# A change to a kernel

A Trainium2 kernel in raw Bass. Each change is traced through the code before it is run; then its result is given, and at the end why.

## The inputs

From the reference program:

~~~python
D_MODEL = 1024
BATCH = 1
SEQ = 512
DEPTH = 2
N_MIXERS = 4
HEAD_DIM = 64
ROPE_THETA = 500000.0
ROT_DIM = HEAD_DIM // 4
Q_BLOCK = 128
A_HEADS = 16
A_KV_HEADS = 4
A_WINDOW = 128
B_HEADS = 16
B_Q_RANK = 384
B_KV_RANK = 256
B_NOPE = 64
B_ROPE = 32
B_V = 64
C_HEADS = 16
C_KV_HEADS = 4
C_CMP_LEN = 32
C_CMP_STRIDE = 16
C_CMP_HIDDEN = 128
C_SEL_LEN = 64
C_N_SEL = 16
C_WINDOW = 512
D_HEADS = 8
D_SUB = 64
M_GROUPS = 4
M_PER_GROUP = 8
M_EXPERTS = M_GROUPS * M_PER_GROUP
M_TOPK = 2
M_HIDDEN = 512
LN_EPS = 1e-5
RMS_EPS = 1e-6
D_MIX = D_MODEL
N_GROUPS = 4
GROUP_WIDTH = D_MIX // N_GROUPS
N_HEADS_GROUP = GROUP_WIDTH // HEAD_DIM
CONF_KERNEL = 31
SHORT_KERNEL = 3
FFN_KERNEL = 3
D_FF = 2816
BLOCK_Q = 128
RET_CHUNK = 128
ROPE_BASE = 10000.0
NORM_EPS = 1e-6
N_IN_SLICES = 12
D_IN = N_IN_SLICES * GROUP_WIDTH
_drawn_inputs = setup_inputs
def setup_inputs(seed=0):
    out = dict(first_inputs(seed))
    for name, value in second_inputs(seed + 1).items():
        if name != "x":
            out[name + "_2"] = value
    return out
def setup_inputs(seed=0):
    import zlib
    import numpy as np
    out = dict(_drawn_inputs(seed))
    spreads = {}
    factors = {'b_q_norm': 7.01, 'b_kv_norm': 3.987, 'conf_dw_b_2': 2.848, 'conf_ln_b_2': 5.999}
    for name, (base, spread) in spreads.items():
        noise = np.random.default_rng([zlib.crc32(name.encode()), seed]).standard_normal(out[name].shape)
        drawn = base * np.exp(spread * noise) if base else spread * noise
        out[name] = jnp.asarray(drawn.astype(out[name].dtype))
    for name, factor in factors.items():
        out[name] = (out[name] * factor).astype(out[name].dtype)
    return out
~~~

## The kernel

This version passes the check below. Parts that the changes do not touch are left out, as marked.

~~~python
import math
from contextlib import ExitStack
import numpy as np
import concourse.bass as bass
from concourse import mybir
F32, BF16, I32, U32 = mybir.dt.float32, mybir.dt.bfloat16, mybir.dt.int32, mybir.dt.uint32
F32R = mybir.dt.float32r
ALU = mybir.AluOpType
ACT = mybir.ActivationFunctionType
AX = mybir.AxisListType
P = 128
SEQ = 512
D = 1024
NT = SEQ // P
ND = D // P
HD = 64
NEG = -1.0e30
DEPTH = 2
# ... lines 19 to 21 left out
B_HEADS, B_QR, B_KVR, B_NOPE, B_ROPE, B_V = 16, 384, 256, 64, 32, 64
GROUPS, PER_GROUP, TOPK, HIDDEN = 4, 8, 2, 512
# ... lines 24 to 31 left out
GW = 256
# ... lines 33 to 60 left out
    for st in starts:
# ... lines 62 to 92 left out
class Stage:
# ... lines 94 to 98 left out
    def sb(self, name, shape, dt=F32):
        return self.ctx.enter_context(self.nc.sbuf_tensor(f"{self.name}_{name}", shape, dt))
# ... lines 101 to 115 left out
class Core:
    def __init__(self, nc, a, out):
        self.nc, self.a, self.out, self.stale = nc, a, out, []
        self.resid = nc.alloc_sbuf_tensor("resid", [P, NT, D], F32)
# ... lines 120 to 124 left out
        self.ps = nc.alloc_psum_tensor("ps", [P, 8, 512], F32)
    def attention_buffers(self, st):
        self.hT, self.ring = st.sb("hT", [P, ND, SEQ]), st.sb("ring", [P, 6, 2048])
    def clear_stale(self, eng):
# ... lines 129 to 141 stand in the diff
                    pool.sem_clear(s)
            @block.vector
            def _(dve):
                for s in sems[third:2 * third]:
                    dve.sem_clear(s)
            @block.scalar
            def _(act):
                for s in sems[2 * third:]:
                    act.sem_clear(s)
        self.free_stale()
    def free_stale(self):
        for st in self.stale:
# ... lines 154 to 158 left out
    def ident(self):
# ... lines 160 to 166 left out
        self.hi, self.lo = st.sb(name + "_hi", shape, F32R), st.sb(name + "_lo", shape, F32R)
# ... lines 168 to 186 left out
class Routing:
    def __init__(self, st, plan, hT, in_blk_kb, in_slot_kb, le_kb, first_kb, then_kb):
        self.hT = hT
# ... lines 190 to 262 left out
    def lay(self, k, dve, link, r):
# ... lines 264 to 291 left out
        for c in range(TOPK):
            own = x.in_blk[:, 4 * c:4 * c + 4, 0, :]
# ... lines 294 to 312 left out
class AfterMix:
    def __init__(self, st, plan, name, gain_kb, small_kb):
        self.gain, self.shift = plan.put(name + "gain", gain_kb, [P, D]), plan.put(name + "shift", gain_kb + 4, [P, D])
        self.stats, self.mv, self.lnv, self.rs, self.eps = plan.row(small_kb, [
            (name + n, shape, F32) for n, shape in (("stats", [P, NT, 2, 6]), ("mv", [P, NT, 2]), ("lnv", [P, NT]), ("rs", [P, NT]), ("eps", [P, 1]))])
        (self.gain_in, self.out_made, self.evacuated, self.counted, self.var_ready, self.logged, self.rooted, self.gained, self.normed) = (
            st.sem(name + n) for n in ("gain_in", "out_made", "evacuated", "counted", "var_ready", "logged", "rooted", "gained", "normed_x"))
    def load_gains(self, k, sp, layer, n):
        sp.dma_start(self.gain[:, :], k.a["ln_g"][layer, n:n + 1, :].to_broadcast([P, D])).then_inc(self.gain_in, 16)
        sp.dma_start(self.shift[:, :], k.a["ln_b"][layer, n:n + 1, :].to_broadcast([P, D])).then_inc(self.gain_in, 16)
    def add(self, k, dve, t, half, bank):
        n = 2 * t + half
        part = k.resid[:, t, half * 512:(half + 1) * 512]
        dve.wait_ge(self.out_made, n + 1)
        dve.scalar_tensor_tensor(part, part, ALPHA, k.ps[:, bank, :], ALU.mult, ALU.add).then_inc(self.evacuated, 1)
        dve.wait_ge(self.evacuated, n + 1)
        dve.bn_stats(self.stats[:, t, half, :], part).then_inc(self.counted, 1)
        if half:
            dve.wait_ge(self.counted, n + 1)
            dve.bn_aggr(self.mv[:, t, :], self.stats[:, t, :, :]).then_inc(self.var_ready, 1)
    def stats_of_sum(self, k, dve, t):
        for half in range(2):
# ... lines 335 to 350 left out
    def finish(self, k, dve, t):
        x = k.resid[:, t, :]
        dve.wait_ge(self.rooted, t + 1)
        dve.wait_ge(self.gained, t + 1)
        dve.scalar_tensor_tensor(x, x, self.rs[:, t:t + 1], self.shift[:, :], ALU.mult, ALU.add).then_inc(self.normed, 1)
# ... lines 356 to 363 left out
class Collect:
    def __init__(self, st, plan, rows_kb, diag_kb, before):
        self.before = before
# ... lines 367 to 370 left out
    def load(self, sp, t):
        src = self.before.y_dram.rearrange("(c t p h) d -> t p c (h d)", c=TOPK, p=P, h=2)[t]
        sp.dma_start(self.rows[t][:, :, :], src).then_inc(self.y_in[t], 16)
    def diagonals(self, k, act):
        for t in range(NT):
# ... lines 376 to 385 stand in the diff
        for half in range(2):
            for c in range(TOPK):
                ins = pe.matmul(k.ps[:, 2 * t + half, :], self.diag[:, c, t, :], self.rows[t][:, c, half * 512:(half + 1) * 512], start=False, stop=c == TOPK - 1)
        ins.then_inc(self.collected, 1)
def take_turned(k, copy, eng, rt, t, half):
    eng.wait_ge(rt.turned, 2 * t + half + 1)
    copy(rt.hT[:, 4 * half:4 * half + 4, t * P:(t + 1) * P], k.ps[:, 4 + half, :].rearrange("p (j c) -> p j c", j=4)).then_inc(rt.taken, 1)
# ... lines 393 to 395 left out
def window_layer(k, base, layer, r, weights):
    st = Stage(k.nc, "win")
    plan = Plan(k, "win", base)
    x = plan.split("x", 0, 16, [P, ND, SEQ])
    ring = [plan.split(f"w{n}", 32 + 16 * n, 40 + 16 * n, [P, 2048]) for n in range(3)]
    second_out = plan.split("w_o2", 16, 24, [P, 2048])
    raw = plan.put("raw", 80, [P, 2, 2048])
# ... lines 403 to 410 left out
     expd, normed, turned, turned_kept, mixed, o_hi, o_lo, cleared, chain) = (st.sem(n) for n in (
        "ident_in", "cst_in", "tab_in", "sink_in", "cast", "x_turned", "x_hi", "x_lo", "hi_made", "lo_made", "proj", "v_kept", "bare_kept",
        "rotated", "placed", "scored", "maxed", "expd", "normed", "turned", "turned_kept", "mixed", "o_hi", "o_lo", "cleared", "chain"))
    x_in, loaded = [st.sem(f"x{t}") for t in range(NT)], [st.sem(f"loaded{n}") for n in range(2)]
    a = k.a
    K, V, Q, O = 0, 1, 2, 6
# ... lines 417 to 422 left out
    cols = lambda t: slice(t * P, (t + 1) * P)
# ... lines 424 to 430 left out
    with k.nc.Block() as block:
        @block.sync
        def _(sp):
            def load(p):
                if p >= 2:
                    sp.wait_ge(lo_made, p - 1)
                dst = raw[:, p % 2, :]
# ... lines 438 to 486 left out
        def _(pool):
            pool.memset(am.eps[:, :], LN_EPS).then_inc(cleared, 1)
            pool.wait_ge(cleared, 1)
        @block.tensor
        def _(pe):
# ... lines 492 to 673 left out
            def high(p):
                free = {3: 2, 4: 6, 5: 8, 6: 10, 7: 12, 8: 14, 9: 14}
                if p in free:
                    act.wait_ge(proj, free[p])
                act.wait_ge(loaded[p % 2], loads_of(p))
                act.activation(laid(p, pieces[p][0][:, :]), as_read(p), ACT.Copy).then_inc(hi_made, 1)
# ... lines 680 to 776 left out
        def _(dve):
            link = Link(dve, chain)
            def split_low(t):
                dve.wait_ge(x_hi, t + 1)
                dve.tensor_tensor(x[1][:, :, cols(t)], by_column(t), x[0][:, :, cols(t)].bitcast(F32), ALU.subtract).then_inc(x_lo, 1)
            def low(p):
                dve.wait_ge(hi_made, p + 1)
                hi, lo = pieces[p]
                dve.tensor_tensor(laid(p, lo[:, :]), as_read(p), laid(p, hi[:, :].bitcast(F32)), ALU.subtract).then_inc(lo_made, 1)
            def rope(q):
                dve.wait_ge(bare_kept, q + 1)
                rope_tile(k, dve, link, bare[:, q % 2, :], k.ps[:, 6 if q < 2 else 3, :], tables, tmp, (rotated, q + 1))
                dst = kT[:, q, :] if q < 2 else qT[:, q - 2, :]
# ... lines 790 to 890 left out
class Routes:
    def __init__(self, nc, name):
        self.weight = nc.alloc_sbuf_tensor(f"{name}_weight", [P, TOPK, NT], F32)
        self.take = nc.alloc_sbuf_tensor(f"{name}_take", [P, COLS], I32)
# ... lines 895 to 900 stand in the diff
class ExpertWeights:
    def __init__(self, k, st):
        self.k = k
        more = st.sb("weights", [P, WEIGHT_SETS - 1, 6, 2048])
        sets = [k.ring[:, :, :]] + [more[:, s] for s in range(WEIGHT_SETS - 1)]
        self.gate_up = [[w[:, 2 * m:2 * m + 2, :].rearrange("p s (j c) -> p (s j) c", c=HIDDEN) for m in range(2)] for w in sets]
        self.down = [w[:, 4:6, :].rearrange("p s (j c) -> p (s j) c", c=D) for w in sets]
        self.loaded = [[st.sem(f"loaded{s}_{c}") for c in range(6)] for s in range(WEIGHT_SETS)]
        self.used = [[st.sem(f"used{s}_{c}") for c in range(6)] for s in range(WEIGHT_SETS)]
    def load(self, sp, layer, s, e, before, chunks=range(6)):
# ... lines 911 to 918 left out
        for c in range(2):
# ... lines 920 to 922 left out
            sp.dma_start(self.down[s][:, 2 * c:2 * c + 2, :].rearrange("p j c -> p (j c)"),
                         a["moe_w_down"][layer, e, c * 256:(c + 1) * 256, :].rearrange("(p j) c -> p (j c)", j=2)).then_inc(self.loaded[s][4 + c], 16)
    def clear(self, eng):
        for sems in self.loaded + self.used:
            for s in sems:
                eng.sem_clear(s)
def for_each_block(eng, n, body):
# ... lines 930 to 932 left out
    for s in range(LAST_SET):
# ... lines 934 to 940 stand in the diff
    take, put = st.sb("take", [SLOTS, 1], I32), st.sb("put", [P, 1], I32)
    (take_set, put_set, rows_turned, xsT_kept, silued, hid_kept, hid_turned, hidT_kept, ys_kept, tick_sp, tick_pool, tick_pe, cleared, grown) = (
        st.sem(n) for n in ("take_set", "put_set", "rows_turned", "xsT_kept", "silued", "hid_kept", "hid_turned", "hidT_kept",
                            "ys_kept", "tick_sp", "tick_pool", "tick_pe", "cleared", "grown"))
# ... lines 945 to 947 left out
    loaded, used = weights.loaded, weights.used
    count = dict(min_val=1, max_val=MAX_BLOCKS - EXPERTS + 1)
    with k.nc.Block() as block:
        @block.sync
        def _(sp):
            n = sp.value_load(r.blocks[0:1, 0:1], **count)
            def free(s, times):
                return lambda c: wait_then_tick(sp, used[s][c], times, tick_sp)
            with sp.Fori(1, TURNS) as i:
                for s in range(WEIGHT_SETS):
                    weights.load(sp, layer, s, i * WEIGHT_SETS + s, free(s, i))
            for s in range(LAST_SET):
                weights.load(sp, layer, s, TURNS * WEIGHT_SETS + s, free(s, TURNS))
# ... lines 961 to 966 stand in the diff
                pool.tensor_copy(take[:, :], r.take[0:SLOTS, bass.ds(b, 1)]).then_inc(take_set, 1)
# ... lines 968 to 990 left out
        def _(pe):
# ... lines 992 to 1030 left out
        def _(act):
            n = act.value_load(r.blocks[0:1, 0:1], **count)
            k.clear_stale(act)
            def body(s, times, b):
                act.wait_ge(used[s][1], times + 1)
                act.activation(silu[:, :], k.ps[:, 2, 0:256], ACT.Silu).then_inc(silued, 1)
                act.wait_ge(ys_out, b * 16)
                act.wait_ge(used[s][5], times + 1)
                act.activation(ys[:, :], k.ps[:, 4, :], ACT.Copy).then_inc(ys_kept, 1)
            for_each_block(act, n, body)
        @block.vector
        def _(dve):
# ... lines 1043 to 1047 left out
            for t in range(NT):
                dve.tensor_scalar(k.resid[:, t, :], k.resid[:, t, :], ALPHA, None, ALU.mult).then_inc(grown, 1)
# ... lines 1050 to 1056 left out
                dve.wait_ge(rows_turned, b + 2)
                dve.tensor_copy(xsT[:, :, :], k.ps[:, 0, :].rearrange("p (j s) -> p j s", j=ND)).then_inc(xsT_kept, 1)
# ... lines 1059 to 1064 stand in the diff
    plan = Plan(k, "lat", base)
    x = plan.split("x", 0, 16, [P, ND, SEQ])
    downs = [plan.split("d0", 32, 40, [P, 2048]), plan.split("d1", 48, 56, [P, 2048]), plan.split("d2", 64, 69, [P, 1280])]
    raw = plan.put("raw", 80, [P, 2, 2048])
    cl = Collect(st, plan, (112, 120, 128, 136), 96, before)
# ... lines 1070 to 1080 left out
    hT = plan.put("hT", 96, [P, ND, SEQ])
    cm = AfterMix(st, plan, "c", 170, 180.75)
# ... lines 1083 to 1085 left out
    (tab_in, small_in, fresh, cleared, hi_made, lo_made, x_turned, x_hi, x_lo, down, c_kept, squared, summed, logged, rooted, scaled, c_hi, c_lo,
     up, bare_kept, rotated, placed, kr_made, q_kept, k_kept, v_kept, scored, maxed, expd, normed, turned, turned_kept, mixed, o_hi, o_lo, chain) = (
        st.sem(n) for n in (
            "tab_in", "small_in", "fresh", "cleared", "hi_made", "lo_made", "x_turned", "x_hi", "x_lo", "down", "c_kept", "squared", "summed",
            "logged", "rooted", "scaled", "c_hi", "c_lo", "up", "bare_kept", "rotated", "placed", "kr_made", "q_kept", "k_kept", "v_kept", "scored",
            "maxed", "expd", "normed", "turned", "turned_kept", "mixed", "o_hi", "o_lo", "chain"))
    loaded = [st.sem(f"loaded{n}") for n in range(2)]
# ... lines 1093 to 1099 stand in the diff
    down_rows = lambda m: P if m < 5 else B_ROPE
    tile_banks = lambda t: k.ps[:, 2 * t:2 * t + 2, :].rearrange("p b c -> p (b c)")
    by_column = lambda t: tile_banks(t).rearrange("p (j c) -> p j c", j=ND)
    cols = lambda t: slice(t * P, (t + 1) * P)
# ... lines 1104 to 1129 left out
            eng.wait_ge({"qn": q_kept, "kn": k_kept, "v": v_kept}[kind], m + 1)
    with k.nc.Block() as block:
# ... lines 1132 to 1143 stand in the diff
                    src = a["b_w_ukv"][0, (p - UKV) * P:(p - UKV + 1) * P, :]
                else:
                    src = a["b_w_o"][0, (p - O) * 2 * P:(p - O + 1) * 2 * P, :].rearrange("(j p) c -> p j c", p=P)
                    dst = dst.rearrange("p (j c) -> p j c", j=2)
                sp.dma_start(dst, src).then_inc(loaded[p % 2], 16)
            def keep_rows(t):
                sp.wait_ge(am.normed, t + 1)
                sp.dma_start(r.x_dram[t * P:(t + 1) * P, :], k.resid[:, t, :]).then_inc(rt.x_out, 16)
# ... lines 1152 to 1161 stand in the diff
            rt.load_router(k, sp, layer)
            load(2)
            load(3)
            sp.wait_ge(down, 2)
# ... lines 1166 to 1184 left out
        def _(pool):
            pool.memset(cm.eps[:, :], LN_EPS).then_inc(cleared, 1)
            pool.memset(rms_eps[:, :], RMS_EPS).then_inc(cleared, 1)
            pool.memset(am.eps[:, :], LN_EPS).then_inc(cleared, 1)
            k.clear_stale(pool)
            weights.clear(pool)
            pool.sem_inc(fresh, 1)
            pool.wait_ge(cleared, 3)
        @block.tensor
        def _(pe):
# ... lines 1195 to 1199 left out
            def down_tile(m, part):
                p = m // 2
                pe.wait_ge(lo_made, done_of(p))
                hi, lo = [y[:, 0:size(p)].rearrange("p (j c) -> p j c", j=ND) for y in downs[p]]
                at = m * P - cuts[p]
                for j in range(ND):
                    ins = split_matmul(pe, k.ps[0:down_rows(m), m, part], [y[:, j, at:at + down_rows(m)] for y in (hi, lo)], [y[:, j, part] for y in x],
                                       j == 0, j == ND - 1)
                return ins
# ... lines 1209 to 1284 left out
            def out_part(t, e):
# ... lines 1286 to 1295 left out
                for j in range(2 * (e % 4), 2 * (e % 4) + 2):
                    if t == 0 and half == 0 and j % 2 == 0:
                        pe.wait_ge(lo_made, done_of(O + j // 2))
                    ins = split_matmul(pe, k.ps[:, out_bank(t, half), :], [y[:, j, cols(t % 2)] for y in o],
# ... lines 1300 to 1323 stand in the diff
            add_squares(4)
# ... lines 1325 to 1369 left out
        def _(act):
            def split_high(t):
                act.wait_ge(x_turned, t + 1)
                act.activation(x[0][:, :, cols(t)], by_column(t), ACT.Copy).then_inc(x_hi, 1)
            def high(p):
                if p in (UQ, UQ + 1, UQ + 2):
                    act.wait_ge(cl.collected, NT)
                elif p == UKV:
                    act.wait_ge(down, 6)
                elif p in (O, O + 1):
                    act.wait_ge(kr_made, 4)
# ... lines 1381 to 1388 stand in the diff
                else:
                    act.activation(whole(p, 0), src, ACT.Copy).then_inc(hi_made, 1)
            def keep_down(m):
                n = down_rows(m)
                act.wait_ge(down, m + 1)
                act.activation(c_raw[0:n, m, :], k.ps[0:n, m, :], ACT.Copy).then_inc(c_kept, 1)
# ... lines 1395 to 1405 left out
            def latent_high(m):
                act.wait_ge(scaled, m + 1)
                dst = c_q[0][:, m, :] if m < 3 else c_kv[0][:, m - 3, :]
                act.activation(dst, c_raw[:, m, :], ACT.Copy).then_inc(c_hi, 1)
            def keep_up(i):
                kind, m = kinds[i]
                act.wait_ge(up, i + 1)
                src = k.ps[:, up_bank(i), :]
# ... lines 1414 to 1431 left out
            def keep_turned(u):
                n = units[u][0]
                for second in range(2 if n >= 2 else 1):
                    nk = min(2, n + 1 - 2 * second)
                    act.wait_ge(turned, turns_to(u) + second + 1)
                    if u and not second:
                        act.wait_ge(mixed, u)
                    act.activation(probsT[:, 2 * second:2 * second + nk, :], k.ps[:, 4:4 + nk, :], ACT.Copy).then_inc(turned_kept, 1)
            def out_high(u):
                n, g = units[u]
                act.wait_ge(mixed, u + 1)
# ... lines 1443 to 1456 stand in the diff
            cm.root(act, 3)
# ... lines 1458 to 1512 left out
        def _(dve):
            link = Link(dve, chain)
            def stats(t):
                dve.wait_ge(cl.collected, t + 1)
                cm.stats_of_sum(k, dve, t)
            def split_low(t):
                dve.wait_ge(x_hi, t + 1)
# ... lines 1520 to 1526 stand in the diff
                else:
                    dve.tensor_tensor(whole(p, 1), src, whole(p, 0).bitcast(F32), ALU.subtract).then_inc(lo_made, 1)
# ... lines 1529 to 1532 left out
            def latent_low(m):
                hi, lo = [(y[:, m, :] if m < 3 else None) for y in c_q] if m < 3 else [y[:, m - 3, :] for y in c_kv]
                dve.wait_ge(c_hi, m + 1)
                dve.tensor_tensor(lo, c_raw[:, m, :], hi.bitcast(F32), ALU.subtract).then_inc(c_lo, 1)
# ... lines 1537 to 1556 left out
            def norms(u):
# ... lines 1558 to 1562 left out
                ins.then_inc(normed, 1)
            def out_low(u):
                n, g = units[u]
# ... lines 1566 to 1571 stand in the diff
            stats(1)
# ... lines 1573 to 1583 stand in the diff
            split_low(2)
            cm.finish(k, dve, 3)
            split_low(3)
# ... lines 1587 to 1631 left out
SLICES = (1, 0, 2, 3, 4, 5, 6, 7, 8, 10, 11, 9)
# ... lines 1633 to 1646 left out
class Rounds:
    def __init__(self, st, name, mix, norm):
        self.mix, self.norm = mix, norm
        self.squared, self.rooted, self.added, self.scaled, self.turned, self.h_hi, self.h_lo = (
            st.sem(f"{name}_{n}") for n in ("squared", "rooted", "added", "scaled", "turned", "h_hi", "h_lo"))
        self.step = mix + norm
class Signals:
    def __init__(self, st, l):
        (self.proj, self.kept, self.zeroed, self.tables_in, self.decay_in, self.scored, self.z_kept, self.z_exp, self.ln_done, self.sp_done,
         self.tri_made, self.subbed, self.sb_done, self.sb_mixed, self.y_high, self.y_low, self.spun, self.placed, self.ret_made, self.ret_done,
         self.ret_mixed, self.ro_kept, self.tapped, self.conv_done, self.stat, self.centred, self.squares, self.logs, self.rsd, self.silu_done,
         self.y_made) = (st.sem(f"{n}{l}") for n in (
            "proj", "kept", "zeroed", "tables_in", "decay_in", "scored", "z_kept", "z_exp", "ln_done", "sp_done",
            "tri_made", "subbed", "sb_done", "sb_mixed", "y_high", "y_low", "spun", "placed", "ret_made", "ret_done",
            "ret_mixed", "ro_kept", "tapped", "conv_done", "stat", "centred", "squares", "logs", "rsd", "silu_done", "y_made"))
# ... lines 1662 to 1667 stand in the diff
    ss, sd, rs = (st.sb(n, [P, 5, 2, NT]) for n in ("ss", "sd", "rs"))
    h, w = Split(st, "h", [P, ND, SEQ]), Split(st, "w", [P, 2, 2048])
    raw = st.sb("raw", [P, 2, 2048])
    plan = Plan(k, "l", k.nc.sbuf_base)
    z = [plan.put(f"z{n}", 5 * n, [P, TRI]) for n in range(2)]
    ln1 = [plan.put(f"ln{n}", 10 + 5 * n, [P, TRI]) for n in range(2)]
    wr = [plan.put(f"wr{n}", (10, 15, 0, 5)[n], [P, TRI]) for n in range(4)]
    tables, tmp, decay = plan.put("tables", 20, [P, 2, SEQ]), plan.put("tmp", 24, [P, 2, SEQ]), plan.put("decay", 28, [P, RET_HEADS, SEQ])
    vt = plan.put("vt", 36, [P, 2, NT, GW])
# ... lines 1677 to 1686 left out
    first = [plan.split(f"first{n}", 8 + 8 * n, 52 + 8 * n, [P, 2048]) for n in range(2)]
# ... lines 1688 to 1697 left out
    rows = plan.put("rows", 32, [P, DEPTH, 3, P])
    cl = Collect(st, plan, (36, 44, 68, 76), 24, before)
# ... lines 1700 to 1709 stand in the diff
    ring += [tuple(y[:, :] for y in x) for x in outs] + in_w
    ring += [ring[AT_OUT], tuple(y[:, :] for y in second_up)] + [in_w[n % 2] for n in range(2, 2 * STEPS)]
    ring += [(in_w + in_h)[d % 4] for d in range(STEPS - 1)] + [tuple(y[:, :] for y in last_down)]
    views = lambda n, j: [x.rearrange("p (j c) -> p j c", j=j) for x in ring[n]]
    loaded, hi_made, lo_made = [st.sem(f"loaded{n}") for n in range(2)], st.sem("hi_made"), st.sem("lo_made")
    rows_in, par_turned, par_kept, first_gain, end_gain_in, chain, stored, cleared = (
        st.sem(n) for n in ("rows_in", "par_turned", "par_kept", "first_gain", "end_gain_in", "chain", "stored", "cleared"))
    sig = [Signals(st, l) for l in range(DEPTH)]
    opening = Rounds(st, "open", False, True)
# ... lines 1719 to 1722 left out
    before_layer = lambda l: ending[l - 1] if l else opening
    n_par = (88, 74, 62)
    a = k.a
# ... lines 1726 to 1738 stand in the diff
            return a["ffn_up_2"][l].rearrange("(j p) (g i c) -> g i p j c", p=P, g=2, c=GW)[(n - AT_UP) % 2, (n - AT_UP) // 2], ND
        return a["ffn_down_2"][l].rearrange("(i j p) c -> i p j c", p=P, j=2)[n - AT_DOWN], 2
    with k.nc.Block() as block:
        @block.sync
        def _(sp):
# ... lines 1744 to 1756 stand in the diff
                sources = [
# ... lines 1758 to 1762 left out
                for s, at, src in sources:
                    sp.dma_start(rows[at:at + src.shape[0], l, s, :], src).then_inc(rows_in, 16)
# ... lines 1765 to 1786 left out
        def _(pool):
            pool.memset(eps[:, :], RMS_EPS).then_inc(cleared, 1)
            pool.memset(ln_eps[:, :], LN_EPS).then_inc(cleared, 1)
            pool.wait_ge(cleared, 2)
            for l in range(DEPTH):
                zeroed = sig[l].zeroed
                pool.wait_ge(sig[l].proj, DONE[CONV])
                pool.memset(glu[:, :, 0:CONF_K - 1], 0.0).then_inc(zeroed, 1)
                pool.wait_ge(zeroed, 1)
                pool.memset(sch[:, :, 0:2], 0.0).then_inc(zeroed, 1)
                pool.wait_ge(zeroed, 2)
        @block.tensor
        def _(pe):
# ... lines 1800 to 1806 left out
            def unit(l, u, cols=slice(0, SEQ)):
                s, i = UNITS[u]
                whi, wlo = views(s, ND)
                for j in range(ND):
                    x = (h.hi[:, j, :], h.lo[:, j, :])
                    if s in (SBV, RV):
                        ins = split_matmul(pe, k.ps[:, unit_bank(u), 0:GW], [y[:, i * P:(i + 1) * P] for y in x], (whi[:, j, :], wlo[:, j, :]), j == 0, j == ND - 1)
                    else:
                        ins = split_matmul(pe, k.ps[:, unit_bank(u), cols], [y[:, j, i * P:(i + 1) * P] for y in (whi, wlo)], [y[:, cols] for y in x],
                                           j == 0, j == ND - 1)
                return ins
# ... lines 1818 to 1824 left out
            def in_halves(l, g, one, piece, made, turns=((), (), (3,), ())):
                pe.wait_ge(g.h_lo, 2)
                for q in range(4):
                    if q % 2 == 0:
                        ready(l, piece + q // 2)
                    one(q, slice(0, 2 * P))
                    for t in turns[q]:
                        turn(g, t)
                pe.wait_ge(g.h_lo, NT)
                for q in range(4):
                    one(q, slice(2 * P, SEQ)).then_inc(made, 1)
# ... lines 1836 to 2012 left out
            def feed_forward(l):
# ... lines 2014 to 2022 left out
                def down(d, t):
# ... lines 2024 to 2053 left out
            def turn_parameters():
                pe.wait_ge(rows_in, DEPTH * 11 * 16)
                for l in range(DEPTH):
# ... lines 2057 to 2069 stand in the diff
                project_out(l)
                feed_forward(l)
        @block.scalar
        def _(act):
            def high(l, n):
# ... lines 2075 to 2092 left out
                elif n >= AT_OUT + 2:
                    act.wait_ge(x.proj, DONE[SCH + n - AT_OUT - 2])
                elif n >= AT_OUT:
                    act.wait_ge(x.ret_mixed, 2)
                elif n >= 4:
                    act.wait_ge(x.proj, DONE[n - 2])
                elif n >= 2:
                    if l:
                        act.wait_ge(sig[l - 1].down_made, NT)
# ... lines 2102 to 2109 stand in the diff
                act.activation(sd[:, r, n, t:t + 1], ss[:, r, n, t:t + 1], ACT.Sqrt, scale=1.0 / D, bias=eps[:, 0:1]).then_inc(g.rooted, 1)
            def finish(g, t, made):
                junk, r = xn_of(g)[t % 2], index_of(g)
                if t >= 2:
                    act.wait_ge(g.turned if g.norm else g.added, t - 1)
                if g.mix:
                    act.wait_ge(made, t + 1)
                    act.activation(junk[:, :], tile_banks(t), ACT.Square, accum_out=ss[:, r, 0, t:t + 1]).then_inc(g.squared, 1)
                    root(g, 0, t)
                if g.norm:
                    act.wait_ge(g.added if g.mix else cm.normed, t + 1)
                    act.activation(junk[:, :], k.resid[:, t, :], ACT.Square, accum_out=ss[:, r, g.mix, t:t + 1]).then_inc(g.squared, 1)
                    root(g, int(g.mix), t)
# ... lines 2123 to 2134 left out
            def mixer(l):
# ... lines 2136 to 2155 left out
                def weights(hd):
# ... lines 2157 to 2256 left out
            def feed_forward(l):
                x = sig[l]
                for i in range(STEPS):
# ... lines 2260 to 2272 left out
                    for m in range(2):
                        act.wait_ge(x.product, 2 * i + m + 1)
                        act.activation(act_t[0][:, 2 * i + m, :], conv_of(m), ACT.Copy).then_inc(x.act_hi, 1)
                for d in range(2, STEPS):
                    high(l, AT_DOWN + d)
            def keep_parameters():
                for l in range(DEPTH):
                    act.wait_ge(par_turned, l + 1)
                    for s in range(3):
                        ins = act.activation(par[:, l, s, 0:n_par[s]], k.ps[:, 6 + l, s * P:s * P + n_par[s]], ACT.Copy)
                    ins.then_inc(par_kept, 1)
            def deviation(t):
# ... lines 2285 to 2304 stand in the diff
                mixer(l)
# ... lines 2306 to 2317 left out
        def _(dve):
            link = Link(dve, chain)
            def low(l, n):
# ... lines 2321 to 2327 stand in the diff
                link(dve.reciprocal(rs[:, r, n, t:t + 1], sd[:, r, n, t:t + 1]))
            def finish(g, t):
                r, xn = index_of(g), xn_of(g)[t % 2]
                if g.mix:
                    inverse_root(g, 0, t)
                    link(dve.scalar_tensor_tensor(xn[:, :], tile_banks(t), rs[:, r, 0, t:t + 1], gains_of(g)[0][:, :], ALU.mult, ALU.mult))
                    dve.tensor_tensor(k.resid[:, t, :], k.resid[:, t, :], xn[:, :], ALU.add).then_inc(g.added, 1)
                    dve.wait_ge(g.added, t + 1)
                if g.norm:
                    inverse_root(g, int(g.mix), t)
                    dve.scalar_tensor_tensor(xn[:, :], k.resid[:, t, :], rs[:, r, int(g.mix), t:t + 1], gains_of(g)[1][:, :], ALU.mult, ALU.mult).then_inc(g.scaled, 1)
            def split_low(g, t):
                dve.wait_ge(g.h_hi, t + 1)
                dve.tensor_tensor(tile_cols(h.lo, t), by_column(t), tile_cols(h.hi, t).bitcast(F32), ALU.subtract).then_inc(g.h_lo, 1)
# ... lines 2342 to 2350 left out
            def mixer(l):
# ... lines 2352 to 2366 left out
                def subtract(hd):
# ... lines 2368 to 2381 left out
                def rope(m):
                    src = ro[:, m, :] if m < 2 else rk[:, m - 2, :]
# ... lines 2384 to 2472 left out
            def feed_forward(l):
                x = sig[l]
                for i in range(STEPS):
# ... lines 2476 to 2488 left out
                    for m in range(2):
                        dve.wait_ge(x.act_hi, 2 * i + m + 1)
                        dve.tensor_tensor(act_t[1][:, 2 * i + m, :], conv_of(m), act_t[0][:, 2 * i + m, :].bitcast(F32), ALU.subtract).then_inc(x.act_lo, 1)
                for d in range(2, STEPS):
                    low(l, AT_DOWN + d)
            def stats(t):
                dve.wait_ge(cl.collected, t + 1)
                cm.stats_of_sum(k, dve, t)
                cm.centre(k, dve, t, tile_banks(t))
            def normed(t):
# ... lines 2499 to 2522 stand in the diff
                low(l, AT_UP)
                low(l, AT_UP + 1)
                dve.wait_ge(sig[l].gains_in, 32)
# ... lines 2526 to 2530 left out
                dve.wait_ge(end_gain_in, 32 if l + 1 < DEPTH else 16 * (2 * DEPTH - 1))
# ... lines 2532 to 2538 left out
def program(nc, a, out):
    k = Core(nc, a, out)
    routes = [Routes(nc, f"r{layer}") for layer in range(DEPTH)]
    base = -(-nc.sbuf_base // 32) * 32
    first = Stage(nc, "first")
# ... lines 2544 to 2552 stand in the diff
          "moe_w_group", "moe_w_expert", "moe_w_gate", "moe_w_up", "moe_w_down", "ln_g", "ln_b",
          "norm_mix_pre_2", "norm_mix_post_2", "norm_ffn_pre_2", "norm_ffn_post_2", "w_in_2", "conf_dw_w_2", "conf_dw_b_2",
# ... lines 2555 to 2568 left out
~~~

## The check

Each version is built for the chip and then run in the instruction-level simulator with its race detector on. The run must end, and the outputs must be finite and agree with the reference within bounds. A version can fail by a data race, a semaphore race, a deadlock, NaN or inf, wrong values, a read of memory that it has not written, or a refusal by the build. The simulator fills memory that was never written with NaN and refuses most reads of bytes that still belong to an earlier tile.

## Change 1, to the kernel above

~~~diff
--- before.py
+++ after.py
@@ -129,13 +129,19 @@
         for st in self.stale:
             for s in st.sems:
                 eng.sem_clear(s)
-    def sweep(self, loads):
+    @property
+    def early(self):
+        return self.hT[:, :, :].rearrange("p (n a) s -> p n (a s)", n=2)
+    def sweep(self, loads, products):
         sems = [s for st in self.stale for s in st.sems]
         third = -(-len(sems) // 3)
         with self.nc.Block() as block:
             @block.sync
             def _(sp):
                 loads(sp)
+            @block.tensor
+            def _(pe):
+                products(pe)
             @block.gpsimd
             def _(pool):
                 for s in sems[:third]:
@@ -376,10 +382,9 @@
             for c in range(TOPK):
                 ins = act.activation(self.diag[:, c, t, :], k.ident, ACT.Copy, scale=self.before.weight[:, c, t:t + 1])
         ins.then_inc(self.spread, 1)
-    def own(self, k, pe):
-        for t in range(NT):
-            for half in range(2):
-                pe.matmul(k.ps[:, 2 * t + half, :], k.ident, k.resid[:, t, half * 512:(half + 1) * 512], start=True, stop=False)
+    def own(self, k, pe, t):
+        for half in range(2):
+            pe.matmul(k.ps[:, 2 * t + half, :], k.ident, k.resid[:, t, half * 512:(half + 1) * 512], start=True, stop=False)
     def add(self, k, pe, t):
         pe.wait_ge(self.spread, 1)
         pe.wait_ge(self.y_in[t], 16)
@@ -895,6 +900,7 @@
         self.put = nc.alloc_sbuf_tensor(f"{name}_put", [P, COLS], I32)
         self.expert = nc.alloc_sbuf_tensor(f"{name}_expert", [1, COLS], I32)
         self.blocks = nc.alloc_sbuf_tensor(f"{name}_blocks", [1, 1], I32)
+        self.early_in = nc.alloc_semaphore(f"{name}_early_in")
         self.rows_in, self.ys_out = nc.alloc_semaphore(f"{name}_rows_in"), nc.alloc_semaphore(f"{name}_ys_out")
         self.x_dram = nc.dram_tensor(f"{name}_x", (SEQ, D), F32, kind="Internal").ap()
         self.y_dram = nc.dram_tensor(f"{name}_y", (SEQ * TOPK * 2, D // 2), F32, kind="Internal").ap()
@@ -934,7 +940,7 @@
         body(s, TURNS, TURNS * WEIGHT_SETS + s)
     with eng.Fori(0, n) as q:
         body(LAST_SET, q + TURNS, q + (EXPERTS - 1))
-def experts(k, layer, r, weights):
+def experts(k, layer, r, weights, early):
     st = Stage(k.nc, f"moe{layer}")
     xs, xsT = st.sb("xs", [SLOTS, D]), st.sb("xsT", [P, ND, SLOTS])
     silu, hid, hidT, ys = st.sb("silu", [P, 256]), st.sb("hid", [P, 256]), st.sb("hidT", [P, 2, P]), st.sb("ys", [P, 512])
@@ -961,6 +967,9 @@
             with sp.Fori(0, n) as q:
                 e = sp.value_load(r.expert[0:1, bass.ds(q + (EXPERTS - 1), 1)], min_val=0, max_val=EXPERTS - 1)
                 weights.load(sp, layer, LAST_SET, e, free(LAST_SET, q + TURNS))
+            for n in range(2):
+                src, j = early(n)
+                sp.dma_start(k.early[:, n, :].rearrange("p (j c) -> p j c", j=j), src).then_inc(r.early_in, 16)
         @block.gpsimd
         def _(pool):
             def gather(b):
@@ -1059,6 +1068,9 @@
             for_each_block(dve, n, body)
     k.free_stale()
     st.retire(k)
+DOWN_CUTS = (0, 256, 512, B_QR + B_KVR + B_ROPE)
+def down_piece(k, p):
+    return k.a["b_w_down"][0, :, DOWN_CUTS[p]:DOWN_CUTS[p + 1]].rearrange("(j p) c -> p j c", p=P), ND
 LAT_UNITS = [(n, g) for n in range(NT) for g in range(4)]
 def latent_layer(k, base, layer, before, r, weights):
     st = Stage(k.nc, "lat")
@@ -1093,7 +1105,8 @@
     a = k.a
     DOWN, UQ, UKV, O = 0, 3, 6, 8
     size = lambda p: (2048, 2048, 1280, 1536, 1536, 1536, 2048, 2048, 2048, 2048, 2048, 2048)[p]
-    cuts = (0, 256, 512, B_QR + B_KVR + B_ROPE)
+    cuts = DOWN_CUTS
+    source = lambda p: k.early[:, p, :] if p < 2 else raw[:, p % 2, 0:size(p)]
     kinds = [("qr", m) for m in range(4)] + [("qn", m) for m in range(8)] + [("kn", m) for m in range(8)] + [("v", m) for m in range(2 * NT)]
     UP = {x: i for i, x in enumerate(kinds)}
     up_bank = lambda i: i % 6 if i < UP[("v", 2)] else 7
@@ -1132,12 +1145,12 @@
         @block.sync
         def _(sp):
             def load(p):
-                if p >= 2:
+                if p >= 4:
                     sp.wait_ge(lo_made, done_of(p - 2))
                 dst = raw[:, p % 2, 0:size(p)]
                 if p < UQ:
-                    src = a["b_w_down"][0, :, cuts[p]:cuts[p + 1]].rearrange("(j p) c -> p j c", p=P)
-                    dst = dst.rearrange("p (j c) -> p j c", j=ND)
+                    src, j = down_piece(k, p)
+                    dst = dst.rearrange("p (j c) -> p j c", j=j)
                 elif p < UKV:
                     src = a["b_w_uq"][0, (p - UQ) * P:(p - UQ + 1) * P, :]
                 elif p < O:
@@ -1152,10 +1165,8 @@
             cl.load(sp, 0)
             cm.load_gains(k, sp, layer - 1, 1)
             cl.load(sp, 1)
-            load(0)
             cl.load(sp, 2)
             cl.load(sp, 3)
-            load(1)
             with k.nc.allow_non_contiguous_dma(reason="640 gains, one to a partition"):
                 sp.dma_start(gains[:, 0:3], a["b_q_norm"][0].rearrange("(j p) -> p j", p=P)).then_inc(small_in, 16)
                 sp.dma_start(gains[:, 3:5], a["b_kv_norm"][0].rearrange("(j p) -> p j", p=P)).then_inc(small_in, 16)
@@ -1300,24 +1311,28 @@
                                        [y[:, (j % 2) * D + half * 512:(j % 2) * D + (half + 1) * 512] for y in outs[j // 2]], j == 0, j == ND - 1)
                 if e % 4 == 3:
                     ins.then_inc(am.out_made, 1)
-            cl.own(k, pe)
+            first, second = slice(0, 2 * P), slice(2 * P, SEQ)
+            cl.own(k, pe, 0)
+            cl.own(k, pe, 1)
             cl.add(k, pe, 0)
+            cl.own(k, pe, 2)
             cl.add(k, pe, 1)
             turn_x(0)
+            cl.own(k, pe, 3)
             cl.add(k, pe, 2)
             turn_x(1)
             cl.add(k, pe, 3)
             pe.wait_ge(x_lo, 2)
-            down_tile(0, slice(0, 2 * P))
+            down_tile(0, first)
             turn_x(2)
-            down_tile(1, slice(0, 2 * P))
+            down_tile(1, first)
+            down_tile(2, first)
             turn_x(3)
+            down_tile(3, first)
             pe.wait_ge(x_lo, NT)
-            for m in range(2):
-                down_tile(m, slice(2 * P, SEQ)).then_inc(down, 1)
-            for m in range(2, 6):
-                down_tile(m, slice(0, SEQ)).then_inc(down, 1)
-                if m < 5:
+            for m in range(6):
+                down_tile(m, second if m < 4 else slice(0, SEQ)).then_inc(down, 1)
+                if 2 <= m < 5:
                     add_squares(m - 2)
             add_squares(3)
             up_unit(0)
@@ -1381,8 +1396,11 @@
                     act.wait_ge(up, UP[("qn", 7)] + 1)
                 elif p >= O + 2:
                     act.wait_ge(up, len(kinds))
-                act.wait_ge(loaded[p % 2], 16 * (p // 2 + 1))
-                src = raw[:, p % 2, 0:size(p)]
+                if p < 2:
+                    act.wait_ge(before.early_in, 32)
+                else:
+                    act.wait_ge(loaded[p % 2], 16 * (p // 2))
+                src = source(p)
                 if split(p):
                     for dst, one in zip(stores(p, 0), parts(p, src)):
                         act.activation(dst, one, ACT.Copy).then_inc(hi_made, 1)
@@ -1443,14 +1461,14 @@
                 if n >= 2:
                     act.wait_ge(am.out_made, 2 * (n - 1))
                 act.activation(o[0][:, 2 * g:2 * g + 2, cols(n % 2)], k.ps[:, 6, 0:2 * P].rearrange("p (i q) -> p i q", i=2), ACT.Copy).then_inc(o_hi, 1)
+            cl.diagonals(k, act)
+            high(0)
+            high(1)
             act.preload_act_table_set("natural_log_exp_and_others")
-            cl.diagonals(k, act)
             act.wait_ge(cleared, 3)
             cm.root(act, 0)
-            high(0)
             cm.root(act, 1)
             split_high(0)
-            high(1)
             split_high(1)
             cm.root(act, 2)
             split_high(2)
@@ -1520,7 +1538,7 @@
                 dve.tensor_tensor(x[1][:, :, cols(t)], by_column(t), x[0][:, :, cols(t)].bitcast(F32), ALU.subtract).then_inc(x_lo, 1)
             def low(p):
                 dve.wait_ge(hi_made, done_of(p))
-                src = raw[:, p % 2, 0:size(p)]
+                src = source(p)
                 if split(p):
                     for lo, hi, one in zip(stores(p, 1), stores(p, 0), parts(p, src)):
                         dve.tensor_tensor(lo, one, hi.bitcast(F32), ALU.subtract).then_inc(lo_made, 1)
@@ -1566,6 +1584,8 @@
                 dve.wait_ge(o_hi, u + 1)
                 at = o[1][:, 2 * g:2 * g + 2, cols(n % 2)], o[0][:, 2 * g:2 * g + 2, cols(n % 2)].bitcast(F32)
                 dve.tensor_tensor(at[0], k.ps[:, 6, 0:2 * P].rearrange("p (i q) -> p i q", i=2), at[1], ALU.subtract).then_inc(o_lo, 1)
+            low(0)
+            low(1)
             stats(0)
             cm.centre(k, dve, 0, tile_banks(0))
             cm.finish(k, dve, 0)
@@ -1573,11 +1593,9 @@
             cm.centre(k, dve, 1, tile_banks(1))
             cm.finish(k, dve, 1)
             split_low(0)
-            low(0)
+            split_low(1)
             stats(2)
             cm.centre(k, dve, 2, tile_banks(2))
-            split_low(1)
-            low(1)
             cm.finish(k, dve, 2)
             stats(3)
             cm.centre(k, dve, 3, tile_banks(3))
@@ -1662,6 +1680,8 @@
         (self.gains_in, self.first_out, self.out_made, self.up_made, self.evacuated, self.convolved, self.silued, self.product, self.act_hi,
          self.act_lo, self.down_used, self.down_made) = (st.sem(f"{n}{l}") for n in (
             "gains_in", "first_out", "out_made", "up_made", "evacuated", "convolved", "silued", "product", "act_hi", "act_lo", "down_used", "down_made"))
+def in_piece(k, l, n):
+    return k.a["w_in_2"][l][:, SLICES[n] * GW:(SLICES[n] + 1) * GW].rearrange("(j p) c -> p j c", p=P), ND
 def second_block(k, before):
     st = Stage(k.nc, "l")
     par, eps, ln_eps = st.sb("par", [P, DEPTH, 3, P]), st.sb("eps", [P, 1]), st.sb("ln_eps", [P, 1])
@@ -1700,10 +1720,8 @@
     cm = AfterMix(st, plan, "c", 0, 84)
     def first_loads(sp):
         cl.load(sp, 0)
-        cm.load_gains(k, sp, DEPTH - 1, 1)
-        for t in range(1, NT):
-            cl.load(sp, t)
-    k.sweep(first_loads)
+        cl.load(sp, 1)
+    k.sweep(first_loads, lambda pe: cl.own(k, pe, 0))
     in_w = [(w.hi[:, n, :], w.lo[:, n, :]) for n in range(2)]
     in_h = [tuple(y[:, 4 * n:4 * n + 4, :].rearrange("p a s -> p (a s)") for y in (h.hi, h.lo)) for n in range(2)]
     ring = [tuple(y[:, :] for y in x) for x in first] + [in_w[n % 2] for n in range(2, N_SLICES)]
@@ -1726,13 +1744,14 @@
     tile_banks = lambda t: k.ps[:, 2 * t:2 * t + 2, :].rearrange("p b c -> p (b c)")
     by_column = lambda t: tile_banks(t).rearrange("p (j c) -> p j c", j=ND)
     tile_cols = lambda x, t: x[:, :, t * P:(t + 1) * P]
+    piece = lambda m: k.early[:, m, :] if m < 2 else raw[:, m % 2, :]
     unit_bank = lambda u: u if u < 8 else u % 2
     up_bank = lambda i, q: 4 * (i % 2) + q
     xn_of = lambda g: out_xn if g in outer else end_xn
     gains_of = lambda g: out_gains if g in outer else end_gains
     def source(l, n):
         if n < AT_OUT:
-            return a["w_in_2"][l][:, SLICES[n] * GW:(SLICES[n] + 1) * GW].rearrange("(j p) c -> p j c", p=P), ND
+            return in_piece(k, l, n)
         if n < AT_UP:
             return a["w_out_2"][l].rearrange("(c j p) n -> c p j n", p=P, j=2)[OUT_ORDER[n - AT_OUT]], 2
         if n < AT_DOWN:
@@ -1744,13 +1763,14 @@
             def load(l, n):
                 m = PIECES * l + n
                 src, j = source(l, n)
-                if m >= 2:
+                if m >= 4:
                     sp.wait_ge(lo_made, m - 1)
                 sp.dma_start(raw[:, m % 2, :].rearrange("p (j c) -> p j c", j=j), src).then_inc(loaded[m % 2], 16)
             def broadcast(dst, name, l, sem):
                 sp.dma_start(dst[:, :], a[name][l:l + 1, :].to_broadcast([P, D])).then_inc(sem, 16)
-            load(0, 0)
-            load(0, 1)
+            cm.load_gains(k, sp, DEPTH - 1, 1)
+            cl.load(sp, 2)
+            cl.load(sp, 3)
             broadcast(end_gains[1], "norm_mix_pre_2", 0, first_gain)
             for l in range(DEPTH):
                 conv_w = a["ffn_conv_w_2"][l].rearrange("c (j p) -> c j p", p=P)
@@ -2057,13 +2077,17 @@
                     for s in range(3):
                         ins = pe.transpose(k.ps[:, 6 + l, s * P:s * P + n_par[s]], rows[0:n_par[s], l, s, :], k.cst[0:n_par[s], C_ID:C_ID + n_par[s]])
                     ins.then_inc(par_turned, 1)
-            cl.own(k, pe)
-            for t in range(NT):
-                cl.add(k, pe, t)
+            cl.own(k, pe, 1)
+            cl.add(k, pe, 0)
+            cl.own(k, pe, 2)
+            cl.add(k, pe, 1)
+            cl.own(k, pe, 3)
+            cl.add(k, pe, 2)
+            cl.add(k, pe, 3)
             turn(opening, 0)
             turn(opening, 1)
             for l in range(DEPTH):
-                in_halves(l, before_layer(l), lambda q, cols: unit(l, q, cols), 0, sig[l].proj, *([((), (2,), (), (3,))] if l == 0 else []))
+                in_halves(l, before_layer(l), lambda q, cols: unit(l, q, cols), 0, sig[l].proj, *([((), (2,), (3,), ())] if l == 0 else []))
                 if l == 0:
                     turn_parameters()
                 mixer(l)
@@ -2102,8 +2126,11 @@
                 elif l:
                     act.wait_ge(sig[l - 1].down_used, 4 + 2 * n)
                 m = PIECES * l + n
-                act.wait_ge(loaded[m % 2], 16 * (m // 2 + 1))
-                act.activation(ring[n][0], raw[:, m % 2, :], ACT.Copy).then_inc(hi_made, 1)
+                if m < 2:
+                    act.wait_ge(before.early_in, 32)
+                else:
+                    act.wait_ge(loaded[m % 2], 16 * (m // 2))
+                act.activation(ring[n][0], piece(m), ACT.Copy).then_inc(hi_made, 1)
             def root(g, n, t):
                 r, v = index_of(g), g.step * t + n + 1
                 act.wait_ge(g.squared, v)
@@ -2285,20 +2312,20 @@
                 act.wait_ge(cm.var_ready, t + 1)
                 act.activation(cm.lnv[:, t:t + 1], cm.mv[:, t, 1:2], ACT.Sqrt, bias=ln_eps[:, 0:1]).then_inc(cm.logged, 1)
             cl.diagonals(k, act)
+            high(0, 0)
+            high(0, 1)
             act.wait_ge(cleared, 2)
             deviation(0)
             finish(opening, 0, None)
             deviation(1)
             split_high(opening, 0)
             finish(opening, 1, None)
-            high(0, 0)
             deviation(2)
             split_high(opening, 1)
-            high(0, 1)
             finish(opening, 2, None)
             deviation(3)
+            finish(opening, 3, None)
             split_high(opening, 2)
-            finish(opening, 3, None)
             split_high(opening, 3)
             for l in range(DEPTH):
                 x = sig[l]
@@ -2321,7 +2348,7 @@
                 m = PIECES * l + n
                 hi, lo = ring[n]
                 dve.wait_ge(hi_made, m + 1)
-                dve.tensor_tensor(lo, raw[:, m % 2, :], hi.bitcast(F32), ALU.subtract).then_inc(lo_made, 1)
+                dve.tensor_tensor(lo, piece(m), hi.bitcast(F32), ALU.subtract).then_inc(lo_made, 1)
             def inverse_root(g, n, t):
                 v, r = g.step * t + n + 1, index_of(g)
                 dve.wait_ge(g.rooted, v)
@@ -2499,24 +2526,24 @@
                 dve.wait_ge(cm.logged, t + 1)
                 dve.reciprocal(cm.rs[:, t:t + 1], cm.lnv[:, t:t + 1]).then_inc(cm.rooted, 1)
                 cm.finish(k, dve, t)
+            low(0, 0)
+            low(0, 1)
             stats(0)
             normed(0)
             stats(1)
             dve.wait_ge(first_gain, 16)
             finish(opening, 0)
             normed(1)
+            stats(2)
             split_low(opening, 0)
-            low(0, 0)
-            stats(2)
             finish(opening, 1)
+            normed(2)
             split_low(opening, 1)
-            low(0, 1)
-            normed(2)
             stats(3)
             finish(opening, 2)
-            split_low(opening, 2)
             normed(3)
             finish(opening, 3)
+            split_low(opening, 2)
             split_low(opening, 3)
             for l in range(DEPTH):
                 mixer(l)
@@ -2544,9 +2571,9 @@
     k.attention_buffers(first)
     weights = ExpertWeights(k, first)
     window_layer(k, base, 0, routes[0], weights)
-    experts(k, 0, routes[0], weights)
+    experts(k, 0, routes[0], weights, lambda n: down_piece(k, n))
     latent_layer(k, base, 1, routes[0], routes[1], weights)
-    experts(k, 1, routes[1], weights)
+    experts(k, 1, routes[1], weights, lambda n: in_piece(k, 0, n))
     first.retire(k)
     second_block(k, routes[1])
 INPUTS = ["x", "a_w_in", "a_sinks", "a_w_o", "b_w_down", "b_q_norm", "b_kv_norm", "b_w_uq", "b_w_ukv", "b_w_o",
~~~

### Trace

1. Hunks, in order.
 - `Core`: `early` views `hT` as two 2048-word pieces; `sweep` gains a tensor-engine body.
 - `Collect.own`: takes one `t`, banks 2t and 2t+1.
 - `Routes`: semaphore `early_in`.
 - `experts`: two DMAs into `k.early`, `early_in` +16 each.
 - Latent helpers: `DOWN_CUTS`, `down_piece`, `source`.
 - Latent loads: `load(0)`, `load(1)` go; the reuse wait starts at p = 4.
 - Latent tensor: `own`/`add` interleaved; first halves of `down_tile` 0..3 early, banks 0..3.
 - Latent scalar: `high(0)`, `high(1)` right after `cl.diagonals`, on `early_in` ≥ 32; later `loaded` counts are 16*(p//2).
 - Latent vector: `low(0)`, `low(1)` first; `split_low(1)` moves up.
 - Second block: `in_piece`, shorter sweep loads with `own(0)`, `piece`, loads, tensor, scalar and vector orders likewise.
 - `program`: passes the two source lambdas.

2. Load counters. Latent pieces 2 and 3 are now the first users of `raw[:, 0]` and `raw[:, 1]`. `high(2)` waits `loaded[0]` ≥ 16*(2//2) = 16, `high(3)` waits `loaded[1]` ≥ 16, and `high(4)` waits 32. `load(4)` waits `done_of(2)`, so piece 2 is consumed before slot 0 is refilled. In the second block m = 4 waits `lo_made` ≥ 3, which is piece 2 done; m = 5 waits 4. The last pieces follow the same formula. Each slot has one outstanding load, so 16 engines' increments cannot mix with another load of the slot.

3. `early_in` receives two DMAs, total 32. Both readers wait for 32, the full count of both, never 16. The Trainium skill's DMA page says only a full count means the data landed; 32 is full for both together. Each `Routes` object owns its semaphore, and latent uses `before`, the second block `routes[1]`, so neither count is reused.

4. Does a 2048-word piece fit? `hT` is [P, 8, 512] fp32, 16384 bytes per partition; `(n a) s` with n = 2 gives 2 × 2048 words, 8192 bytes each. Down pieces 0 and 1 are 8 × 256 words, and input slices 8 × 256. Shapes agree, and the DMA's `p (j c) -> p j c` view keeps partitions in dim 0.

5. Who else uses those bytes in the latent layer? `base` is taken before `first`, and `attention_buffers(first)` puts `hT` at base+0..16 KiB. `plan.split("x", 0, 16, ...)` puts x's high part at base+0..16 KiB. Can `split_high(0)` overwrite a piece before `low(1)` reads it? On the scalar queue `high(0)` and `high(1)` precede it. It also waits `x_turned` ≥ 1; the transposed tile comes from `cm.finish(k, dve, 0)`, issued on the vector queue after `low(0)` and `low(1)`. The wait inside `turn_x` is left out, but the transpose needs the finished rows. The vector queue is strict FIFO, so that overlay is ordered by the normed chain.

6. Latent PSUM. `down_tile(2, first)` and `down_tile(3, first)` write banks 2 and 3, which held x tile 1. Those banks are read by `split_high(1)` and `split_low(1)`. `pe.wait_ge(x_lo, 2)` stands before `down_tile(0, first)`, so both reads are over. Starting a group on columns 256..511 clears the bank's written-bits, but columns 0..255 are already closed sums and receive no further matmul. `turn_x(2)` and `turn_x(3)` use banks 4..7. `split_low(1)` before `stats(2)` introduces no ring: it needs `turn_x(1)`, which needs `add(2)` and finished tile 1, neither of which needs `stats(2)`.

7. The sweep in the second block. `own(0)` writes banks 0 and 1 from `resid` after the expert block has ended. `add(0)` accumulates later with `start=False`; no other start touches those banks in between. `cl.load` 0 and 1 run in the sweep and 2 and 3 in the main block, each once, and `load_gains` once. The queue orders agree: `normed(2)` before `stats(3)` follows scalar `deviation(2)`.

8. Who owns base+0..16 KiB in the second block? Here `first.retire(k)` precedes `second_block`. Does retirement really give the bytes back? Its body is left out. `first` holds 16 + 48 KiB and at least one more 48 KiB set, 112 KiB; stage "l" adds h 32, w 32, raw 16 KiB, and its plan reaches beyond 84 KiB. That is more than 270 KiB, over 208 usable, so the bytes must be returned and "l" starts at base.

9. Layout of "l" in allocation order: `par` is [P, 2, 3, 128] fp32, 3072 bytes, base+0..3072. Next comes `eps` at base+3072, then `ln_eps`, both before `ss`, `sd`, `rs` and `h.hi`. Even with padding, `eps` and `ln_eps` lie far below base+8192, inside `early[:, 0, :]`. `h.hi` covers the rest of `early`.

10. Are the writers of those tensors held until the pieces are consumed? `ss` and `h.hi` are written by scalar work that depends on `cm.normed`, after `low(0, 1)` on the vector queue. `rs` is vector work that waits for `g.rooted`, which that scalar work raises. `par` comes from `keep_parameters`, late. The remaining writer is the pool engine, whose block body begins
 `pool.memset(eps[:, :], RMS_EPS).then_inc(cleared, 1)`
 `pool.memset(ln_eps[:, :], LN_EPS).then_inc(cleared, 1)`
 with no wait in front. Does the sweep give it an order? The sweep's pool body only clears semaphores, and the sweep ends before this block starts, so it is ordered after neither `high(0, 0)` nor `low(0, 0)`.

11. Following the readers: scalar runs `cl.diagonals`, then `high(0, 0)`, which waits `early_in` ≥ 32 and reads `early[:, 0, :]`, words 0..2047, including word 768 where `eps` sits. Its `cleared` ≥ 2 wait comes after both highs. Vector `low(0, 0)` waits only `hi_made` ≥ 1 and reads the same words. Nothing joins pool's two memsets to either read. Nor does pool wait for `early_in`, so the memsets are also unordered with the DMA write. If the memset comes first, the DMA destroys the epsilon; if it lands between the DMA and the reads, the piece has 1e-6 and 1e-5 in place of two weights in each partition. Separate engines run their own streams, so only a semaphore would order them.

12. Weighing. The latent half closes through the normed chain and `x_lo` ≥ 2. The second block has an overlay whose pool write has no edge to the reads or to the DMA; that is present on every schedule, and the race detector should report it before the altered values reach an output. A complaint about reading retired or reassigned bytes is the nearest alternative, then wrong values. The forecast is a data race on `eps`/`ln_eps` against `early` piece 0.

Verdict before the run: it fails with a data race (chance of passing: 12 in 100).

### Result

The version failed with a data race.

~~~text
RaceCondition: Single-core race (core 0)
WRITE(l_eps) without proper synchronization with prior op WRITE(first_hT) that updates r1_early_in to 16, but this WRITE only waited on r1_early_in >= 0. The prior op is SDMA packets on HWDGE queue of SP (qSPDynamicHW) engines 0,1,2,3,4,5,6,7,8,9,10,11,12,13,14,15 (#447 on engine 0).
Prior Instruction I-6266 :  SP DMACopy out=[dt.float32@first_hT_set:[[4096, 128], [256, 8], [1, 256]]] in=[dt.float32@in_w_in_2_set+256:[[3072, 128], [393216, 8], [1, 256]]] queue=qSPDynamicHW mode=Copy oob_is_err=True cce_op=AluOpType.bypass single_packet=False ant_dge_precooked=True  update:S[r1_early_in]+=16
Current Instruction I-7560 :  PL Memset out=[dt.float32@l_eps_set:[[1, 128], [1, 1]]] mode=Const constant=897988541  update:S[l_cleared]++1
  Fil
~~~

## Trying a fix

Steps 10 and 11 found this fault. WRITE(l_eps), I-7560, is pool's memset of `eps`; WRITE(first_hT), I-6266, is the `early` DMA that raises `r1_early_in` to 16. The wait on `r1_early_in` is 0, so pool needs an edge behind DMA, `high` and `low`.

~~~diff
--- before.py
+++ after.py
@@ -1806,4 +1806,5 @@
         @block.gpsimd
         def _(pool):
+            pool.wait_ge(lo_made, 2)
             pool.memset(eps[:, :], RMS_EPS).then_inc(cleared, 1)
             pool.memset(ln_eps[:, :], LN_EPS).then_inc(cleared, 1)
~~~

`lo_made` reaches 2 only after both `low` reads, which follow both `high` reads and `early_in` at 32, so both memsets come behind every early access. No ring arises: scalar and vector issue these pieces before anything that needs `cleared`. Later increments of `lo_made` follow the counted ones on the vector queue. The other overlaid tensors are ordered by waits that lead back to `cm.normed`. A fault hidden in the reordered second block remains the main risk. Chance of passing: 84 in 100.

The patched version passed the check.

The run confirms that one wait in front of the two memsets removes the race and that it closes no ring; the patched version was not run on a chip. The patch cures the fault. It gives up only the early start of pool's memsets, and the prefetch stays. Both tensors lie in piece 0, so a wait for 1 should do, by the layout; no run tested that count.

## Why change 1 failed

The message shows a write not ordered behind a DMA's landing, and the Trainium skill's DMA page says that only the full count shows that the data landed. The deciding rule: bytes that a prefetch fills may be given other contents only by a write ordered behind that landing and behind the prefetch's readers. Before the change no load into `hT` was left in flight when the expert block ended, so the memsets needed no wait.

A chip would be exposed too, since engines are unsynchronized: a memset before the landing loses epsilon, and one between landing and reads alters weights. Not run on a chip.

The trace in hindsight. Steps 9 to 11 decided it, and they hold.

Step 8 rested on the left-out body of `retire` and on a weight-set count that is not printed. The result settles that doubt, since `l_eps` does overlap `first_hT`. Step 5 inferred the wait inside `turn_x`, and step 2 used the left-out `done_of`. The patched version keeps the latent overlay and PSUM order of steps 5 and 6, so the check accepts them. No second fault was claimed, and none showed.

To carry over. When a prefetch is left in flight into a buffer that a later stage reallocates, lay out in bytes the new stage's tensors that overlap the buffer. Check that each writer of the shared bytes, small memsets on another engine included, is ordered behind the prefetch and its readers, by a wait of its own or through a chain of waits and queue order.
